# A change to a kernel

A Trainium2 kernel in Tile for eight cores. Each change is traced through the code before it is run; then its result is given, and at the end why.

## The inputs

From the reference program:

~~~python
D_MODEL = 1024
BATCH = 1
SEQ = 512
DEPTH = 1
LRU_WIDTH = 1024
LRU_HEADS = 16
LRU_HEAD_DIM = LRU_WIDTH // LRU_HEADS
LRU_CONV = 4
LRU_C = 8.0
HYENA_WIDTH = 1024
HYENA_ORDER = 2
HYENA_CONV = 3
FILTER_EMB = 33
FILTER_BANDS = (FILTER_EMB - 1) // 2
FILTER_HIDDEN = 64
DECAY_FAST = 0.3
DECAY_SLOW = 1.5
DECAY_TARGET = 1e-2
N_BRANCHES = 2
IN_COLS = 2 * LRU_WIDTH + (HYENA_ORDER + 1) * HYENA_WIDTH + N_BRANCHES * D_MODEL
N_EXPERTS = 16
CAPACITY_FACTOR = 2
D_FF_EXPERT = 2 * D_MODEL
EPS = 1e-6
kernel_name = "hybrid_rglru_hyena_ecmoe_encoder"
~~~

The reference program's inputs, by name, type and shape, before any split over the cores:

~~~text
x: bfloat16 [1, 512, 1024]
g_mix: bfloat16 [1, 1024]
w_in: bfloat16 [1, 1024, 7168]
conv_a_w: bfloat16 [1, 4, 1024]
conv_a_b: bfloat16 [1, 1024]
lru_w_r: bfloat16 [1, 2, 16, 64, 64]
lru_b_r: bfloat16 [1, 2, 1024]
lru_w_i: bfloat16 [1, 2, 16, 64, 64]
lru_b_i: bfloat16 [1, 2, 1024]
lru_lambda: bfloat16 [1, 2, 1024]
w_a_out: bfloat16 [1, 1024, 1024]
conv_b_w: bfloat16 [1, 3, 3072]
conv_b_b: bfloat16 [1, 3072]
filt_w1: bfloat16 [1, 33, 64]
filt_b1: bfloat16 [1, 64]
filt_w2: bfloat16 [1, 64, 64]
filt_b2: bfloat16 [1, 64]
filt_w3: bfloat16 [1, 64, 4096]
filt_freq: bfloat16 [1, 2, 64]
filt_bias: bfloat16 [1, 2, 1024]
w_b_out: bfloat16 [1, 1024, 1024]
w_o: bfloat16 [1, 1024, 1024]
g_ffn: bfloat16 [1, 1024]
w_router: bfloat16 [1, 1024, 16]
w_gate: bfloat16 [1, 16, 1024, 2048]
w_up: bfloat16 [1, 16, 1024, 2048]
w_down: bfloat16 [1, 16, 2048, 1024]
g_final: bfloat16 [1024]
~~~

## The kernel

This version passes the check below.

~~~python
import math
import ml_dtypes
import numpy as np
import concourse.bass as bass
from concourse import mybir
ALL = ("core_a", "core_b", "hbm")
BF = mybir.dt.bfloat16
FH = mybir.dt.float16
F32 = mybir.dt.float32
ACT = mybir.ActivationFunctionType
ALU = mybir.AluOpType
AX = mybir.AxisListType
EPS = 1e-6
SQ = 8.0
CONTIG = "R (a b) f -> S (R a) b f"
GROUPS = [list(range(8))]
XS = 64.0
DEPTH = 5
def input_shard_spec():
    return {
        "conv_a_w": (None, None, ALL),
        "conv_a_b": (None, ALL),
        "lru_w_r": (None, None, ALL, None, None),
        "lru_b_r": (None, None, ALL),
        "lru_w_i": (None, None, ALL, None, None),
        "lru_b_i": (None, None, ALL),
        "lru_lambda": (None, None, ALL),
        "filt_bias": (None, None, ALL),
        "w_a_out": (None, None, ALL),
        "w_b_out": (None, None, ALL),
        "w_o": (None, None, ALL),
        "w_gate": (None, ALL, None, None),
        "w_up": (None, ALL, None, None),
        "w_down": (None, ALL, None, None),
    }
def _consts():
    n = np.arange(512)
    ph = 2.0 * np.pi * (((2 * n[:, None] + 1) * (2 * n[None, :] + 1)) % 4096) / 4096.0
    dft = np.cos(ph).reshape(4, 128, 512).transpose(1, 0, 2).reshape(128, 2048).astype(np.float16)
    ident = np.eye(128).astype(np.float16)
    identx = (np.eye(128) * XS).astype(np.float16)
    identb = np.eye(128).astype(ml_dtypes.bfloat16)
    tri = (np.arange(128)[:, None] < np.arange(128)[None, :]).astype(np.float16)
    al = (np.pi * (2 * n + 1) / 2048.0).reshape(4, 128).T
    t = n.reshape(4, 128).T
    sgn = np.where(np.arange(128) % 2 == 0, 1.0, -1.0)[:, None]
    cf = np.concatenate(
        [np.cos(al) / 32.0, np.sin(al) / 32.0, -np.sin(al) / 32.0, -t / 511.0, sgn], 1
    ).astype(np.float32)
    cf2 = np.concatenate([np.eye(128), np.tile(np.arange(64)[None, :], (128, 1)), np.arange(128)[:, None] % 64], 1).astype(np.float32)
    tt = np.linspace(0.0, 1.0, 512)
    w = 2.0 * math.pi / 512 * n
    f = np.linspace(1e-4, 15, 16)
    z = np.concatenate([tt[:, None], np.cos(w[:, None] * f), -np.sin(w[:, None] * f)], 1)
    z = np.ascontiguousarray(np.concatenate([z, np.ones((512, 1))], 1).T).astype(np.float32)
    dl = np.abs(np.linspace(math.log(1e-2) / 1.5, math.log(1e-2) / 0.3, 1024)).astype(np.float32)
    dcy = np.exp(-tt[:, None] * dl[None, :])
    dcy = dcy.reshape(4, 128, 8, 128).transpose(2, 1, 0, 3).reshape(1024, 512).astype(np.float16)
    dstep = np.tile(np.exp(-dl / 511.0).reshape(8, 1, 128), (1, 64, 1)).reshape(512, 128).astype(np.float16)
    return dict(
        dec=dcy, dstep=dstep, dft=dft, ident=ident, identb=identb, tri=tri, cf=cf, cf2=cf2, z=z, identx=identx
    )
def kernel(tc, ins, outs):
    nc = tc.nc
    out = outs[0]
    cd = {k: nc.inline_tensor(a, name=f"cst_{k}") for k, a in _consts().items()}
    pid = nc.sync.partition_id()
    pidv = nc.vector.partition_id()
    with (
        tc.sbuf_pool(name="big", bufs=1) as bigp,
        tc.sbuf_pool(name="cst", bufs=1) as cp,
        tc.psum_pool(name="ps", bufs=8) as pp,
    ):
        def ps(shape=(128, 512), dt=F32):
            return pp.tile(list(shape), dt, name="ps")
        def big(kb, shape, dt, name):
            return bigp.tile(list(shape), dt, name=name, offset=int(kb * 1024))
        def sm(shape, dt, name):
            return cp.tile(list(shape), dt, name=name)
        S, A, P = nc.sync, nc.scalar, nc.gpsimd
        V, T = nc.vector, nc.tensor
        ET = mybir.EngineType
        with tc.manual_schedule(engines={ET.PE, ET.Activation, ET.DVE, ET.Pool, ET.SP}):
            x_sb = big(0, [128, 4, 1024], BF, "x_sb")
            xv = ins["x"][0].rearrange("(t p) d -> p t d", p=128)
            ident = sm([128, 128], FH, "ident")
            identb = sm([128, 128], BF, "identb")
            zt = big(30, [34, 512], F32, "zt")
            w1b = sm([34, 64], BF, "w1b")
            w2b = sm([65, 64], BF, "w2b")
            fqb = sm([65, 2, 64], BF, "fqb")
            prA = sm([16, 128], BF, "prA")
            prB = sm([32, 128], BF, "prB")
            cf = sm([128, 17], F32, "cf")
            pre = sm([128, 1], F32, "pre")
            zero = sm([128, 512], FH, "zero")
            tri = sm([128, 128], FH, "tri")
            identx = sm([128, 128], FH, "identx")
            iota = sm([128, 64], FH, "iota")
            cf2 = sm([128, 193], F32, "cf2")
            gfin = sm([128, 4, 32], BF, "gfin")
            nhalf = sm([128, 4], F32, "nhalf")
            V.memset(pre[:], 0.0)
            V.memset(zero[:], 0.0)
            V.memset(prA[:], 0.0)
            V.memset(prB[:], 0.0)
            w_in = big(16, [128, 7, 8, 128], BF, "w_in")
            wv = ins["w_in"][0].rearrange("(k p) (g c) -> p k g c", p=128, c=1024)
            def load_win(g):
                S.dma_start(out=w_in[:, g], in_=wv[:, :, g, bass.ds(pid * 128, 128)])
            own = lambda ap3: ap3[:, :, bass.ds(pid * 128, 128)]
            def warm(n):
                d = ps()
                for _ in range(n):
                    T.matmul(d[:], zero[:, 0:128], zero[:], start=True, stop=True)
            h1 = big(40, [65, 512], F32, "h1")
            h2 = big(42, [64, 513], FH, "h2")
            lwc = sm([128, 2, 2, 64], BF, "lwc")
            fb = sm([1, 256], BF, "fb")
            for t in range(4):
                S.dma_start(out=x_sb[:, t, :], in_=xv[:, t, :])
            load_win(2)
            A.dma_start(out=zt[:], in_=cd["z"][:, :])
            A.dma_start(out=w2b[0:64, :], in_=ins["filt_w2"][0])
            nc.scalar.activation(pre[:], pre[:], ACT.Sin)
            P.dma_start(out=fqb[:], in_=ins["filt_freq"][0:1].broadcast_to([65, 2, 64]))
            P.dma_start(out=w1b[0:33, :], in_=ins["filt_w1"][0])
            P.dma_start(out=w1b[33:34, :], in_=ins["filt_b1"][:, :])
            P.dma_start(out=w2b[64:65, :], in_=ins["filt_b2"][:, :])
            P.dma_start(out=ident[:], in_=cd["ident"][:, :])
            P.dma_start(out=prA[0:8, :], in_=ins["g_mix"][0].rearrange("(k p) -> k p", k=8))
            P.memset(nhalf[:], -0.5)
            P.memset(h1[64:65, :], 1.0)
            P.dma_start(out=prA[8:10, :], in_=ins["lru_lambda"][0])
            P.dma_start(out=cf[:], in_=cd["cf"][:, :])
            P.memset(h2[:, 512:513], 0.0)
            S.dma_start(
                out=prB[9:18, :],
                in_=ins["conv_b_w"][0].rearrange("k (g c) -> (k g) c", c=1024)[:, bass.ds(pid * 128, 128)],
            )
            S.dma_start(
                out=prB[18:21, :],
                in_=ins["conv_b_b"][0].rearrange("(g c) -> g c", g=3)[:, bass.ds(pid * 128, 128)],
            )
            load_win(0)
            S.dma_start(out=prB[0:4, :], in_=ins["conv_a_w"][0])
            S.dma_start(out=prB[4:5, :], in_=ins["conv_a_b"][:, :])
            dft = big(32, [128, 2, 4, 512], FH, "dft")
            S.dma_start(out=dft[:, 0].rearrange("p b c -> p (b c)"), in_=cd["dft"][:, :])
            S.dma_start(out=prB[5:7, :], in_=ins["lru_b_r"][0])
            S.dma_start(out=prB[7:9, :], in_=ins["lru_b_i"][0])
            w3b = sm([64, 4, 128], BF, "w3b")
            S.dma_start(out=w3b[:], in_=own(ins["filt_w3"][0].rearrange("h (q c) -> h q c", q=4)))
            dec = big(44, [128, 4, 128], FH, "dec")
            dstep = sm([64, 128], FH, "dstep")
            S.dma_start(out=dstep[:], in_=cd["dstep"][bass.ds(pid * 64, 64), :])
            S.dma_start(out=dec[:].rearrange("p t c -> p (t c)"), in_=cd["dec"][bass.ds(pid * 128, 128), :])
            for g in (3, 4, 1, 5, 6):
                load_win(g)
            wa = sm([128, 8, 128], BF, "wa")
            wb = sm([128, 8, 128], BF, "wb")
            wo = sm([128, 8, 128], BF, "wo")
            wr = sm([128, 16], BF, "wr")
            for tl, nm in ((wb, "w_b_out"), (wa, "w_a_out"), (wo, "w_o")):
                S.dma_start(out=tl[:], in_=ins[nm][0].rearrange("(p k) c -> p k c", p=128))
            S.dma_start(out=wr[:], in_=ins["w_router"][0, bass.ds(pid * 128, 128), :])
            S.dma_start(
                out=gfin[:],
                in_=ins["g_final"].rearrange("(h d) -> h d", h=4)[None, :, bass.ds(pid * 32, 32)].broadcast_to(
                    [128, 4, 32]
                ),
            )
            MAGIC = 12582912.0
            w1 = sm([34, 64], F32, "w1")
            w2 = sm([65, 64], F32, "w2")
            mu = [big(88, [64, 512], F32, "mu"), big(88, [64, 512], F32, "mu")]
            mv = [big(90, [64, 512], F32, "mv"), big(90, [64, 512], F32, "mv")]
            def reduce_arg(l, mps):
                V.tensor_scalar(mv[l][:], mps[:], MAGIC, MAGIC, op0=ALU.add, op1=ALU.subtract)
                V.tensor_tensor(mu[l][:], mps[:], mv[l][:], op=ALU.subtract)
            warm(9)
            V.scalar_tensor_tensor(w1[:], w1b[:], 1.0 / (2.0 * math.pi), fqb[0:34, 0], op0=ALU.mult, op1=ALU.mult)
            mp0 = ps((64, 512))
            T.matmul(mp0[:], w1[:], zt[:], start=True, stop=True)
            xnT = big(8, [128, 8, 512], FH, "xnT")
            ss = sm([128, 4], F32, "ss")
            rs = sm([128, 4], F32, "rs")
            xn = big(56, [128, 4, 1024], FH, "xn")
            jks = [big(64 + 2 * t, [128, 1024], BF, "jk") for t in range(4)]
            for t in range(3):
                nc.scalar.activation(jks[t][:], x_sb[:, t, :], ACT.Square, accum_out=ss[:, t : t + 1])
            pca = sm([128, 16], F32, "pca")
            warm(9)
            V.scalar_tensor_tensor(
                jks[3][:], x_sb[:, 3, :], 1.0, x_sb[:, 3, :], op0=ALU.mult, op1=ALU.mult, accum_out=ss[:, 3:4]
            )
            V.tensor_scalar(rs[:], ss[:], 1.0 / 1024, EPS, op0=ALU.mult, op1=ALU.add)
            P.tensor_tensor(rs[:], rs[:], nhalf[:], op=ALU.pow)
            for gi, nm in enumerate(("lru_w_r", "lru_w_i")):
                P.dma_start(out=lwc[:, gi], in_=ins[nm][0].rearrange("d h i j -> (h i) d j"))
            P.dma_start(out=fb[:], in_=ins["filt_bias"][0].rearrange("(a n) c -> a (n c)", a=1))
            V.tensor_copy(identb[:], ident[:])
            p_ps = ps((128, 16), BF)
            T.transpose(p_ps[:], prA[:], identb[0:16, 0:16])
            reduce_arg(0, mp0)
            V.scalar_tensor_tensor(w2[:], w2b[:], 1.0 / (2.0 * math.pi), fqb[:, 1], op0=ALU.mult, op1=ALU.mult)
            nc.scalar.activation(h1[0:64, :], mu[0][:], ACT.Sin, scale=6.283185)
            V.tensor_copy(pca[:], p_ps[:])
            tps = [ps((128, 2, 512), FH) for _ in range(4)]
            mp1 = ps((64, 512))
            for t in range(4):
                V.tensor_scalar(xn[:, t, :], x_sb[:, t, :], rs[:, t : t + 1], None, op0=ALU.mult)
                for k in range(8):
                    T.transpose(
                        tps[k // 2][:, k % 2, t * 128 : t * 128 + 128], xn[:, t, k * 128 : k * 128 + 128], ident[:]
                    )
                if t == 1:
                    T.matmul(mp1[:], w2[:], h1[:], start=True, stop=True)
            pc = sm([128, 32], F32, "pc")
            pb_ps = ps((128, 32), BF)
            T.transpose(pb_ps[:], prB[:], identb[0:32, 0:32])
            for k in range(8):
                if k in (2, 5, 7):
                    nc.scalar.activation(xnT[:, k, :], tps[k // 2][:, k % 2], ACT.Copy, scale=pca[:, k : k + 1])
                else:
                    V.tensor_scalar(xnT[:, k, :], tps[k // 2][:, k % 2], pca[:, k : k + 1], None, op0=ALU.mult)
                if k == 1:
                    V.tensor_scalar(mv[1][:], mp1[:], MAGIC, MAGIC, op0=ALU.add, op1=ALU.subtract)
                if k == 4:
                    V.tensor_tensor(mu[1][:], mp1[:], mv[1][:], op=ALU.subtract)
                if k == 5:
                    nc.scalar.activation(h2[:, 0:512], mu[1][:], ACT.Sin, scale=6.283185)
            V.tensor_copy(pc[:], pb_ps[:])
            hs = sm([128, 2], F32, "hs")
            hs2 = sm([128, 2], F32, "hs2")
            nc.scalar.activation(hs[:], pca[:, 8:10], ACT.Softplus, scale=-1.0)
            axp = sm([128, 515], FH, "axp")
            P.memset(axp[:, 0:2], 0.0)
            P.memset(axp[:, 514:515], 0.0)
            hyp = big(76, [128, 3, 514], FH, "hyp")
            P.memset(hyp[:, :, 0:1], 0.0)
            P.memset(hyp[:, :, 513:514], 0.0)
            lw = sm([128, 2, 2, 128], BF, "lw")
            P.memset(lw[:], 0.0)
            quart = sm([128, 1], F32, "quart")
            P.memset(quart[:], 0.25 / 256)
            xa = big(84, [128, 512], FH, "xa")
            z0 = big(80, [128, 512], FH, "z0")
            gx = big(72, [128, 2, 512], FH, "gx")
            gel = big(86, [128, 512], FH, "gel")
            gab = big(74, [128, 2, 512], FH, "gab")
            def proj(g):
                p = ps()
                for k in range(8):
                    T.matmul(p[:], w_in[:, g, k, :], xnT[:, k, :], start=(k == 0), stop=(k == 7))
                return p
            def convb_mm(i):
                p = ps()
                for k in range(3):
                    T.matmul(p[:], dg[:, 4 + 3 * k + i, :], hyp[:, i, k : k + 512], start=(k == 0), stop=(k == 2))
                return p
            def convb_out(i, p, dst):
                if i == 0:
                    nc.scalar.activation(dst, p[:], ACT.Identity, bias=pc[:, 18:19])
                else:
                    nc.scalar.activation(dst, p[:], ACT.Identity, bias=cb16[:, i : i + 1], scale=1.0 / 16)
            w3h = sm([64, 2, 2, 128], FH, "w3h")
            w3v = w3b[:].rearrange("h (n d) c -> h d n c", n=2)
            V.tensor_copy(w3h[:, 0], w3v[:, 0])
            V.tensor_tensor(w3h[:, 1], w3v[:, 1], dstep[:, None, :].broadcast_to([64, 2, 128]), op=ALU.mult)
            pq = big(48, [128, 2, 4, 256], FH, "pq")
            def fmm(t):
                fps = ps()
                fv = fps[:].rearrange("p (d n c) -> p d n c", d=2, n=2)
                for d in range(2):
                    T.matmul(fv[:, d], h2[:, t * 128 + d : t * 128 + d + 128], w3h[:, d], start=True, stop=True)
                return fv
            def fdve(t, fv):
                hd = big(52 + 2 * (t % 2), [128, 2, 2, 128], FH, "hd")
                V.tensor_tensor(hd[:], fv, dec[:, None, None, t, :].broadcast_to([128, 2, 2, 128]), op=ALU.mult)
                hdf = hd[:].rearrange("p d n c -> p d (n c)")
                if t == 0:
                    V.tensor_tensor(hdf[0:1, 0], hdf[0:1, 0], fb[:], op=ALU.add)
                V.tensor_tensor(pq[:, 0, t, :], hdf[:, 0], hdf[:, 1], op=ALU.add)
                V.tensor_tensor(pq[:, 1, t, :], hdf[:, 1], hdf[:, 0], op=ALU.subtract)
            def s_half(t):
                V.tensor_scalar(dft[:, 1, t, :], dft[:, 0, t, ::-1], cf[:, 16:17], None, op0=ALU.mult)
            dg = sm([128, 13, 128], BF, "dg")
            for j in (4, 7, 10, 0, 1, 2, 3, 5, 8, 11, 6, 9, 12):
                col = j if j < 4 else j + 5
                P.tensor_scalar(dg[:, j, :], identb[:], pc[:, col : col + 1], 1.0, op0=ALU.mult, op1=ALU.mult)
                if j == 10:
                    for hh in range(2):
                        r = slice(hh * 64, hh * 64 + 64)
                        P.tensor_copy(lw[r, :, :, r], lwc[r].rearrange("p g d j -> p d g j"))
            cb16 = sm([128, 3], F32, "cb16")
            hb = sm([128, 4], F32, "hb")
            for t in range(4):
                s_half(t)
            pp2 = proj(2)
            fv0, fv1 = fmm(0), fmm(1)
            nc.scalar.copy(hyp[:, 0, 1:513], pp2[:])
            fdve(0, fv0)
            pp0 = proj(0)
            fdve(1, fv1)
            fv2, fv3 = fmm(2), fmm(3)
            p = convb_mm(0)
            nc.scalar.copy(axp[:, 2:514], pp0[:])
            fdve(2, fv2)
            convb_out(0, p, z0[:])
            fdve(3, fv3)
            V.tensor_scalar(cb16[:], pc[:, 18:21], 1.0 / 16, None, op0=ALU.mult)
            V.tensor_scalar(hb[:], pc[:, 5:9], 0.5, None, op0=ALU.mult)
            V.tensor_scalar(hs2[:], hs[:], -8.0, None, op0=ALU.mult)
            V.tensor_scalar(hs[:], hs[:], -4.0, None, op0=ALU.mult)
            p = ps()
            for k in range(4):
                T.matmul(p[:], dg[:, k, :], axp[:, k : k + 512], start=(k == 0), stop=(k == 3))
            nc.scalar.activation(xa[:], p[:], ACT.Identity, bias=pc[:, 4:5])
            kre = big(68, [128, 4, 256], FH, "kre")
            kim = big(70, [128, 4, 256], FH, "kim")
            def spec(f):
                kp = ps()
                for a in range(2):
                    for t in range(4):
                        T.matmul(
                            kp[:, a * 256 : a * 256 + 256],
                            dft[:, a, t, f * 128 : f * 128 + 128],
                            pq[:, a, t, :],
                            start=(t == 0),
                            stop=(t == 3),
                        )
                return kp
            def rot(f, kp):
                k1 = big(92 + 2 * (f % 2), [128, 512], F32, "k1")
                nc.scalar.activation(k1[:, 0:256], kp[:, 0:256], ACT.Copy, scale=cf[:, f : f + 1])
                nc.scalar.activation(k1[:, 256:512], kp[:, 0:256], ACT.Copy, scale=cf[:, 4 + f : 5 + f])
                V.scalar_tensor_tensor(
                    kre[:, f, :], kp[:, 256:512], cf[:, 8 + f : 9 + f], k1[:, 0:256], op0=ALU.mult, op1=ALU.add
                )
                V.scalar_tensor_tensor(
                    kim[:, f, :], kp[:, 256:512], cf[:, f : f + 1], k1[:, 256:512], op0=ALU.mult, op1=ALU.add
                )
            def tr_z(zc):
                tps = ps((128, 512), FH)
                for t in range(4):
                    T.transpose(tps[:, t * 128 : t * 128 + 128], zc[:, t * 128 : t * 128 + 128], ident[:])
                zT = big(85, [128, 512], FH, "zT")
                V.tensor_copy(zT[:], tps[:])
                return zT
            def fwd(hf, zT):
                up_ = ps()
                for a in range(2):
                    for f in range(2):
                        for t in range(4):
                            T.matmul(
                                up_[:, a * 256 + f * 128 : a * 256 + f * 128 + 128],
                                dft[:, a, t, (2 * hf + f) * 128 : (2 * hf + f) * 128 + 128],
                                zT[:, t * 128 : t * 128 + 128],
                                start=(t == 0),
                                stop=(t == 3),
                            )
                return up_
            def fwd_out(hf, up_):
                u16 = big(88 + hf, [128, 2, 2, 128], FH, "u16")
                nc.scalar.copy(u16[:].rearrange("p a f c -> p (a f c)"), up_[:])
                return u16
            def spec_mul(n, hf, u16):
                kr = kre[:, None, 2 * hf : 2 * hf + 2, n * 128 : n * 128 + 128].broadcast_to([128, 2, 2, 128])
                ki = kim[:, None, 2 * hf : 2 * hf + 2, n * 128 : n * 128 + 128].broadcast_to([128, 2, 2, 128])
                ta = big(52 + hf, [128, 2, 2, 128], FH, "ta")
                tb = big(54 + hf, [128, 2, 2, 128], FH, "tb")
                y2 = big(90 + hf, [128, 2, 2, 128], FH, "y2")
                V.tensor_tensor(ta[:], u16[:], kr, op=ALU.mult)
                V.tensor_tensor(tb[:], u16[:, ::-1], ki, op=ALU.mult)
                V.tensor_tensor(y2[:, 0], ta[:, 0], tb[:, 0], op=ALU.add)
                V.tensor_tensor(y2[:, 1], ta[:, 1], tb[:, 1], op=ALU.subtract)
                return y2
            def inv(yp, hf, y2):
                for a in range(2):
                    for f in range(2):
                        T.matmul(
                            yp[:],
                            y2[:, a, f, :],
                            dft[:, a, 2 * hf + f, :],
                            start=(hf == 0 and a == 0 and f == 0),
                            stop=(hf == 1 and a == 1 and f == 1),
                        )
            aa = big(56, [128, 2, 512], F32, "aa")
            om = big(60, [128, 2, 512], F32, "om")
            ti = big(64, [128, 2, 512], FH, "ti")
            om16 = big(66, [128, 2, 512], FH, "om16")
            hsc = sm([128, 2, 512], FH, "hsc")
            def gate_mm(d, gi):
                gp = ps()
                T.matmul(gp[:], lw[:, d, gi, :], xa[:], start=True, stop=True)
                return gp
            def gate_out(gp, d, gi):
                nc.scalar.activation(
                    (aa, ti)[gi][:, d, :], gp[:], ACT.Tanh, scale=0.5, bias=hb[:, 2 * gi + d : 2 * gi + d + 1]
                )
            prC = sm([8, 128], BF, "prC")
            P.dma_start(out=tri[:], in_=cd["tri"][:, :])
            P.dma_start(out=identx[:], in_=cd["identx"][:, :])
            P.dma_start(out=cf2[:], in_=cd["cf2"][:, :])
            P.dma_start(out=prC[:], in_=ins["g_ffn"][0].rearrange("(k p) -> k p", k=8))
            zT = tr_z(z0)
            kp0 = spec(0)
            g00, g01 = gate_mm(0, 0), gate_mm(0, 1)
            kp1 = spec(1)
            g10, g11 = gate_mm(1, 0), gate_mm(1, 1)
            rot(0, kp0)
            gate_out(g00, 0, 0)
            gate_out(g10, 1, 0)
            u0 = fwd(0, zT)
            rot(1, kp1)
            u16a = fwd_out(0, u0)
            kp2 = spec(2)
            kp3 = spec(3)
            y2a = spec_mul(0, 0, u16a)
            rot(2, kp2)
            u1 = fwd(1, zT)
            rot(3, kp3)
            u16b = fwd_out(1, u1)
            pp3 = proj(3)
            gate_out(g01, 0, 1)
            gate_out(g11, 1, 1)
            y2b = spec_mul(0, 1, u16b)
            nc.scalar.copy(hyp[:, 1, 1:513], pp3[:])
            yp = ps()
            inv(yp, 0, y2a)
            p = convb_mm(1)
            inv(yp, 1, y2b)
            convb_out(1, p, gx[:, 0, :])
            for d in range(2):
                nc.scalar.activation(
                    om[:, d, :], aa[:, d, :], ACT.Exp, scale=hs2[:, d : d + 1], bias=hs2[:, d : d + 1]
                )
            V.tensor_scalar(ti[:], ti[:], 1.0, None, op0=ALU.add)
            xo = sm([128, 4, 128], FH, "xo")
            xoT = sm([128, 512], FH, "xoT")
            V.tensor_scalar(xo[:], x_sb[:, :, bass.ds(pidv * 128, 128)], 1.0 / XS, None, op0=ALU.mult)
            xps = ps((128, 512), FH)
            for t in range(4):
                T.transpose(xps[:, t * 128 : t * 128 + 128], xo[:, t, :], ident[:])
            V.tensor_copy(xoT[:], xps[:])
            V.tensor_copy(iota[:], cf2[:, 128:192])
            pg = sm([128, 8], F32, "pg")
            p_ps = ps((128, 8), BF)
            T.transpose(p_ps[:], prC[:], identb[0:8, 0:8])
            V.tensor_copy(pg[:], p_ps[:])
            wrf = sm([128, 16], F32, "wrf")
            V.tensor_scalar(wrf[:], wr[:], pg[:, bass.ds(pidv, 1)], None, op0=ALU.mult)
            z1 = big(81, [128, 512], FH, "z1")
            V.tensor_tensor(z1[:], yp[:], gx[:, 0, :], op=ALU.mult)
            pp4 = proj(4)
            zT = tr_z(z1)
            V.tensor_tensor(ti[:], ti[:], xa[:, None, :].broadcast_to([128, 2, 512]), op=ALU.mult)
            for d in range(2):
                nc.scalar.activation(
                    aa[:, d, :], aa[:, d, :], ACT.Exp, scale=hs[:, d : d + 1], bias=hs[:, d : d + 1]
                )
            V.tensor_scalar(om[:], om[:], 1.0, None, op0=ALU.min)
            u0 = fwd(0, zT)
            u1 = fwd(1, zT)
            nc.scalar.copy(hyp[:, 2, 1:513], pp4[:])
            nc.scalar.activation(om16[:], om[:], ACT.Sqrt, scale=-0.25 / 256, bias=quart[:])
            V.memset(om16[:, 0, 0:1], 0.5 / 16)
            V.memset(om16[:, 1, 511:512], 0.5 / 16)
            u16a = fwd_out(0, u0)
            u16b = fwd_out(1, u1)
            p = convb_mm(2)
            pp1 = proj(1)
            V.tensor_tensor(ti[:], ti[:], om16[:], op=ALU.mult)
            V.tensor_tensor_scan(hsc[:, 0, :], aa[:, 0, :], ti[:, 0, :], 0.0, op0=ALU.mult, op1=ALU.add)
            y2a = spec_mul(1, 0, u16a)
            y2b = spec_mul(1, 1, u16b)
            convb_out(2, p, gx[:, 1, :])
            nc.scalar.activation(gel[:], pp1[:], ACT.Gelu_apprx_tanh)
            V.tensor_tensor_scan(
                hsc[:, 1, ::-1], aa[:, 1, ::-1], ti[:, 1, ::-1], 0.0, op0=ALU.mult, op1=ALU.add
            )
            pp5 = proj(5)
            yp = ps()
            inv(yp, 0, y2a)
            inv(yp, 1, y2b)
            ua = big(83, [128, 512], FH, "ua")
            V.tensor_tensor(ua[:], hsc[:, 0, :], hsc[:, 1, :], op=ALU.add)
            V.tensor_tensor(ua[:], ua[:], gel[:], op=ALU.mult)
            ub = big(82, [128, 512], FH, "ub")
            ub_done = V.scalar_tensor_tensor(
                ub[:], yp[:], 1.0 / XS, gx[:, 1, :], op0=ALU.mult, op1=ALU.mult
            )
            nc.scalar.activation(gab[:, 0, :], pp5[:], ACT.Tanh, scale=0.5)
            pp6 = proj(6)
            nc.scalar.activation(gab[:, 1, :], pp6[:], ACT.Tanh, scale=0.5)
            V.tensor_scalar(gab[:], gab[:], 0.5, 0.5, op0=ALU.mult, op1=ALU.add)
            warm(6)
        def allgather_at(cc, sem, dst, src, pat="R p f -> S p R f"):
            sizes = {"b": 8} if "b" in pat else None
            return cc.remote_dma_broadcast_einops(dst, src, remote_sem=sem, repeat=pat, sizes=sizes)
        def allgather(dst, src, pat="R p f -> S p R f"):
            with tc.collective(replica_groups=GROUPS, shared_outs=[dst], sems=1) as cc:
                inc = allgather_at(cc, cc.sems[0], dst, src, pat)
                cc.wait_inc(cc.sems[0], inc, acquire=[dst])
        uaall = big(19 * 8, [128, 8, 512], FH, "uaall")
        uball = big(20 * 8, [128, 8, 512], FH, "uball")
        keys = []
        for e in range(2):
            for j in range(4):
                keys += [("g", e, j), ("u", e, j)]
        for c in range(4):
            keys += [("d", 0, c), ("d", 1, c)]
        blocks = list(range(12, 19)) + [5, 0, 6, 7, 8, 2, 4, 19, 20, 1] + [12, 13, 14, 15, 5, 0, 6]
        order = [(k, qt) for k in keys[:-2] for qt in range(4)] + [(k, qt) for qt in range(4) for k in keys[-2:]]
        chunks = {}
        inflight = []
        def dep(d, on, why):
            tc.add_manual_dep(
                d.ins,
                on.ins.name,
                mybir.DependencyInfo(mybir.DependencyClass.Sync, mybir.DependencyReason.DATA),
                reason=why,
            )
        def load_q(n, after=None):
            for _ in range(n):
                key, qt = order[len(inflight)]
                e = key[1]
                if qt == 0:
                    shape = [128, 16, 256] if key[0] == "d" else [128, 8, 512]
                    chunks[key] = big(8 * blocks[keys.index(key)], shape, BF, "wch")
                w = chunks[key]
                rows = w.shape[1] // 4
                if key[0] == "d":
                    src = ins["w_down"][0, e].rearrange("(j p) d -> p j d", p=128)
                    src = src[:, :, 256 * key[2] : 256 * key[2] + 256]
                else:
                    nm = "w_gate" if key[0] == "g" else "w_up"
                    src = ins[nm][0, e].rearrange("(k p) f -> p k f", p=128)[:, :, key[2] * 512 : key[2] * 512 + 512]
                part = slice(rows * qt, rows * qt + rows)
                d = S.dma_start(out=w[:, part], in_=src[:, part])
                if after is not None:
                    dep(d, after, "keep the queues free for an exchange")
                depth = DEPTH if len(inflight) < 80 else DEPTH - 1
                if len(inflight) >= depth:
                    dep(d, inflight[-depth], "bound the weights in flight")
                inflight.append(d)
        load_q(34)
        with tc.collective(replica_groups=GROUPS, shared_outs=[uaall[:], uball[:]], sems=2) as cc:
            inc_a = allgather_at(cc, cc.sems[0], uaall[:], ua[:], CONTIG)
            inc_b = allgather_at(cc, cc.sems[1], uball[:], ub[:], CONTIG)
            cc.wait_inc(cc.sems[0], inc_a, acquire=[uaall[:]])
            cc.wait_inc(cc.sems[1], inc_b, acquire=[uball[:]])
        load_q(6, ub_done)
        mg = big(87, [128, 512], FH, "mg")
        def mix(w, g):
            yps = ps()
            for k in range(8):
                T.matmul(yps[:], w[:, k, :], g[:, k, :], start=(k == 0), stop=(k == 7))
            return yps
        def warm_on(src, n):
            d = ps()
            for _ in range(n):
                T.matmul(d[:], src[:, 0:128], src[:], start=True, stop=True)
        m1 = big(88, [128, 512], F32, "t1")
        m2 = big(90, [128, 512], F32, "t2")
        ya = mix(wa, uaall)
        V.scalar_tensor_tensor(m1[:], ya[:], 16.0 / XS, gab[:, 0, :], op0=ALU.mult, op1=ALU.mult)
        warm_on(ub, 3)
        yb = mix(wb, uball)
        V.tensor_tensor(m2[:], yb[:], gab[:, 1, :], op=ALU.mult)
        mg_done = V.tensor_tensor(mg[:], m1[:], m2[:], op=ALU.add)
        mgall = big(8, [128, 8, 512], FH, "mgall")
        allgather(mgall[:], mg[:], CONTIG)
        load_q(7, mg_done)
        warm_on(mg, 12)
        x1T = big(80, [128, 512], F32, "x1T")
        sqT = big(82, [128, 512], FH, "sqT")
        epsb = sm([128, 1], F32, "epsb")
        V.memset(epsb[:], EPS / (XS * XS))
        onesh = sm([128, 1], FH, "onesh")
        V.memset(onesh[:], 1.0)
        lg = sm([128, 68], F32, "lg")
        x1s = big(84, [128, 512], FH, "x1s")
        with tc.manual_schedule(engines={ET.PE}):
            xT = ps()
            for k in range(8):
                T.matmul(xT[:], wo[:, k, :], mgall[:, k, :], start=(k == 0), stop=False)
            T.matmul(xT[:], ident[:], xoT[:], start=False, stop=True)
            V.tensor_copy(x1T[:], xT[:])
            nc.scalar.activation(sqT[:], xT[:], ACT.Square, scale=SQ)
            nc.scalar.activation(pre[:], sqT[:, 0:1], ACT.Exp, scale=0.0)
            xs = ps()
            lp = ps((128, 68))
            for t in range(4):
                o = xs[:, t * 128 : t * 128 + 128]
                for k in range(8):
                    T.matmul(o, mgall[:, k, t * 128 : t * 128 + 128], wo[:, k, :], start=(k == 0), stop=False)
                T.matmul(o, ident[:], xo[:, t, :], start=False, stop=True)
                if t == 0:
                    for q in range(4):
                        T.matmul(
                            lp[:, q * 17 : q * 17 + 16], x1T[:, q * 128 : q * 128 + 128], wrf[:], start=True, stop=True
                        )
                    for q in range(4):
                        T.matmul(
                            lp[:, q * 17 + 16 : q * 17 + 17], sqT[:, q * 128 : q * 128 + 128], onesh[:],
                            start=True, stop=True,
                        )
        lg_done = V.tensor_copy(lg[:], lp[:])
        lgall = big(85, [128, 8, 68], F32, "lgall")
        nc.scalar.copy(x1s[:], xs[:])
        x1all = big(24, [128, 8, 512], FH, "x1all")
        with tc.collective(replica_groups=GROUPS, shared_outs=[lgall[:], x1all[:]], sems=2) as cc:
            inc_a = allgather_at(cc, cc.sems[0], lgall[:], lg[:])
            inc_b = allgather_at(cc, cc.sems[1], x1all[:], x1s[:])
            cc.wait_inc(cc.sems[0], inc_a, acquire=[lgall[:]])
            cc.wait_inc(cc.sems[1], inc_b, acquire=[x1all[:]])
        load_q(21, lg_done)
        warm_on(x1s, 8)
        L = sm([128, 4, 17], F32, "L")
        with tc.manual_schedule(engines={ET.DVE, ET.Activation}):
            rstd = sm([128, 4], F32, "rstd")
            lgv = lgall[:].rearrange("p r (t e) -> p t e r", t=4)
            V.tensor_reduce(L[:, :, 16], lgv[:, :, 16], axis=AX.X, op=ALU.add)
            V.tensor_scalar(rstd[:], L[:, :, 16], 1.0 / (1024 * SQ * SQ), EPS / (XS * XS), op0=ALU.mult, op1=ALU.add)
            P.tensor_tensor(rstd[:], rstd[:], nhalf[:], op=ALU.pow)
            V.tensor_reduce(L[:, :, 0:16], lgv[:, :, 0:16], axis=AX.X, op=ALU.add)
            lr = sm([128, 4, 16], F32, "lr")
            mx = sm([128, 4], F32, "mx")
            V.tensor_reduce(mx[:], L[:, :, 0:16], axis=AX.X, op=ALU.max)
            V.tensor_tensor(lr[:], L[:, :, 0:16], mx[:, :, None].broadcast_to([128, 4, 16]), op=ALU.subtract)
            V.tensor_tensor(lr[:], lr[:], rstd[:, :, None].broadcast_to([128, 4, 16]), op=ALU.mult)
            nc.scalar.activation(lr[:], lr[:], ACT.Exp)
            V.tensor_reduce(mx[:], lr[:], axis=AX.X, op=ALU.add)
            V.reciprocal(mx[:], mx[:])
            af = sm([128, 4, 2], F32, "af")
            V.tensor_tensor(
                af[:], lr[:, :, bass.ds(pidv * 2, 2)], mx[:, :, None].broadcast_to([128, 4, 2]), op=ALU.mult
            )
        bsb = [big(88 + 2 * e, [128, 512], F32, "bsb%d" % e) for e in range(2)]
        gt = [big(72 + 4 * e, [128, 4, 512], FH, "gt%d" % e) for e in range(2)]
        eq = [big(80 + e, [128, 4, 128], FH, "eq%d" % e) for e in range(2)]
        oh = [sm([128, 4, 64], FH, "oh%d" % e) for e in range(2)]
        xe = [sm([128, 8, 64], FH, "xe%d" % e) for e in range(2)]
        hT = sm([128, 2, 16, 64], BF, "hT")
        cnt = sm([128, 4, 2], F32, "cnt")
        cv = sm([128, 4, 4], FH, "cv")
        cvT = sm([4, 512], FH, "cvT")
        cvall = sm([48, 512], FH, "cvall")
        xr = sm([128, 4, 4, 32], FH, "xr")
        xb = x1all[:].rearrange("p (c u) (t b k) -> p u b c t k", u=2, t=4, b=4)
        def bcast(e):
            bs = []
            for a in range(2):
                b = ps((128, 256))
                for t in range(2):
                    T.matmul(
                        b[:, t * 128 : t * 128 + 128],
                        af[:, 2 * a + t, e : e + 1].broadcast_to([128, 128]),
                        cf2[:, 0:128],
                        start=True,
                        stop=True,
                    )
                bs.append(b)
            return bs
        def beats(e, js):
            for j in js:
                a = af[:, j, e : e + 1]
                if j > 0:
                    V.tensor_scalar(gt[e][:, j, 0 : 128 * j], bsb[e][:, 0 : 128 * j], a, None, op0=ALU.is_lt)
                if j < 3:
                    n1 = 128 * (j + 1)
                    V.tensor_scalar(gt[e][:, j, n1:], bsb[e][:, n1:], a, None, op0=ALU.is_le)
        def signs(e):
            for j in range(4):
                nc.scalar.activation(
                    eq[e][:, j], bsb[e][:, 128 * j : 128 * j + 128], ACT.Sign, scale=-1.0, bias=af[:, j, e : e + 1]
                )
        def diag(e):
            V.tensor_tensor(eq[e][:], eq[e][:], tri[:, None, :].broadcast_to([128, 4, 128]), op=ALU.add)
            V.tensor_scalar(eq[e][:], eq[e][:], 0.0, None, op0=ALU.is_gt)
        def count(e):
            cps = ps((128, 4))
            for t in range(4):
                others = [j for j in range(4) if j != t]
                for j in others:
                    T.matmul(
                        cps[:, t : t + 1], gt[e][:, j, t * 128 : t * 128 + 128], onesh[:],
                        start=(j == others[0]), stop=False,
                    )
                T.matmul(cps[:, t : t + 1], eq[e][:, t, :], onesh[:], start=False, stop=True)
            return cps
        def onehot(e, cps):
            for t in range(4):
                V.tensor_scalar(
                    oh[e][:, t, :], iota[:], cps[:, t : t + 1], rstd[:, t : t + 1],
                    op0=ALU.is_equal, op1=ALU.mult,
                )
            V.tensor_copy(cnt[:, :, e], cps[:])
        def gather(e):
            gs = []
            for hf in range(2):
                g = ps((128, 256))
                for r4 in range(4):
                    for t in range(4):
                        T.matmul(
                            g[:, r4 * 64 : r4 * 64 + 64],
                            x1all[:, hf * 4 + r4, t * 128 : t * 128 + 128],
                            oh[e][:, t, :],
                            start=(t == 0),
                            stop=(t == 3),
                        )
                gs.append(g)
            return gs
        def evac(e, gs):
            for hf in range(2):
                V.tensor_tensor(
                    xe[e][:, 4 * hf : 4 * hf + 4, :],
                    gs[hf][:].rearrange("p (r c) -> p r c", r=4),
                    pg[:, 4 * hf : 4 * hf + 4, None].broadcast_to([128, 4, 64]),
                    op=ALU.mult,
                )
        def gate_up(e, j):
            pts = []
            for kind in ("g", "u"):
                pt = ps((128, 256))
                w = chunks[(kind, e, j)]
                for f in range(4):
                    for k in range(8):
                        T.matmul(
                            pt[:, f * 64 : f * 64 + 64], w[:, k, f * 128 : f * 128 + 128], xe[e][:, k, :],
                            start=(k == 0), stop=(k == 7),
                        )
                pts.append(pt)
            sg = big(92 + j % 2, [128, 256], F32, "sg")
            nc.scalar.activation(sg[:], pts[0][:], ACT.Silu)
            return sg, pts[1]
        def hidden(e, j, sg, up_):
            V.tensor_tensor(
                hT[:, e, 4 * j : 4 * j + 4, :].rearrange("p f c -> p (f c)"), sg[:], up_[:], op=ALU.mult
            )
        def combine_mm(r):
            rows = []
            for base in (0, 32):
                b = ps()
                for e in range(2):
                    k = base + 2 * r + e
                    T.matmul(
                        b[e * 64 : e * 64 + 64, :],
                        ident[base : base + 16, k : k + 1].broadcast_to([16, 64]),
                        cvall[base : base + 16, :],
                        start=True,
                        stop=True,
                    )
                rows.append(b)
            return rows
        gate_last = []
        def combine_weights(r, rows):
            gate = big(94 + r % 2, [128, 512], FH, "gate")
            nc.scalar.copy(gate[:], rows[1][:])
            gate_last[:] = [gate]
            V.scalar_tensor_tensor(
                pall[:, r, :], rows[0][:], cf2[:, 192:193], gate[:], op0=ALU.is_equal, op1=ALU.mult
            )
        with tc.manual_schedule(engines={ET.PE, ET.DVE, ET.Activation}):
            b0 = bcast(0)
            nc.scalar.copy(bsb[0][:, 0:256], b0[0][:])
            V.tensor_copy(bsb[0][:, 256:512], b0[1][:])
            b1 = bcast(1)
            warm_on(x1s, 7)
            signs(0)
            for a in range(2):
                nc.scalar.copy(bsb[1][:, 256 * a : 256 * a + 256], b1[a][:])
            beats(0, range(4))
            diag(0)
            c0 = count(0)
            signs(1)
            beats(1, (0, 1))
            onehot(0, c0)
            warm_on(x1s, 3)
            g0 = gather(0)
            beats(1, (2,))
            evac(0, g0)
            beats(1, (3,))
            diag(1)
            load_q(26)
            s0 = gate_up(0, 0)
            c1 = count(1)
            onehot(1, c1)
            hidden(0, 0, *s0)
            s1 = gate_up(0, 1)
            g1 = gather(1)
            for c in range(4):
                V.tensor_copy(
                    xr[:, :, c],
                    xb[:, bass.ds((pidv & 4) >> 2, 1), bass.ds(pidv & 3, 1), c].rearrange("p u b t k -> p (u b t) k"),
                )
            V.tensor_copy(cv[:, :, 0:2], cnt[:])
            V.tensor_copy(cv[:, :, 2:4], af[:])
            hidden(0, 1, *s1)
            evac(1, g1)
            tps = ps((4, 512), FH)
            for t in range(4):
                T.transpose(tps[:, t * 128 : t * 128 + 128], cv[:, t, :], ident[:])
            nc.scalar.copy(cvT[:], tps[:])
            with tc.collective(replica_groups=GROUPS, shared_outs=[cvall[:]], sems=2) as cc:
                incs = [
                    allgather_at(
                        cc, cc.sems[q], cvall[32 * q : 32 * q + 16], cvT[2 * q : 2 * q + 2], "R p f -> S (R p) f"
                    )
                    for q in range(2)
                ]
                for q in range(2):
                    cc.wait_inc(cc.sems[q], incs[q], acquire=[cvall[32 * q : 32 * q + 16]])
            for j in (2, 3):
                hidden(0, j, *gate_up(0, j))
            pall = big(24, [128, 8, 512], FH, "pall")
            for j in range(4):
                sj = gate_up(1, j)
                rows = [combine_mm(r) for r in (2 * j, 2 * j + 1)]
                hidden(1, j, *sj)
                for r in (0, 1):
                    combine_weights(2 * j + r, rows[r])
            nc.scalar.activation(pre[:], gate_last[0][:, 0:1], ACT.Sqrt, scale=0.0, bias=epsb[:, 0:1])
        CW = (96, 32)
        ye = [big(78, [128, 8, 96], BF, "ye0"), big(79.5, [128, 8, 32], BF, "ye1")]
        yeall = [sm([128, 8, w], BF, "yeall%d" % w) for w in CW]
        yo = [[sm([128, w + 2], F32, "yo%d%d" % (w, a)) for a in range(2)] for w in CW]
        yoall = [
            [big(56 + 6.25 * h + (3.125, 1.125)[h] * a, [128, 8, w + 2], F32, "yoall%d%d" % (h, a)) for a in range(2)]
            for h, w in enumerate(CW)
        ]
        yout = big(80, [128, 4, 1024], BF, "yout")
        def start_combine(h):
            fs = []
            for a in range(2):
                f = ps((128, 2 * CW[h]))
                T.matmul(
                    f[:].rearrange("p (t c) -> p t c", t=2),
                    identx[:],
                    xr[:].rearrange("p t c k -> p t (c k)")[:, 2 * a : 2 * a + 2, 96 * h : 96 * h + CW[h]],
                    start=True,
                    stop=False,
                )
                fs.append(f)
            return fs
        dm = ps()
        def filler(n):
            for _ in range(n):
                T.matmul(dm[:], zero[:, 0:128], zero[:], start=True, stop=True)
        def down(yps, c, e, jj):
            T.matmul(
                yps[e * 64 : e * 64 + 64, :],
                hT[:, e, jj, :],
                chunks[("d", e, c)][:, jj, :],
                start=(jj == 0),
                stop=(jj == 15),
            )
        def combine(h, fs, pieces=(0, 1)):
            w = CW[h]
            for a in pieces:
                f = fs[a]
                for t in range(2):
                    for r in range(8):
                        T.matmul(
                            f[:, t * w : t * w + w],
                            pall[:, r, (2 * a + t) * 128 : (2 * a + t) * 128 + 128],
                            yeall[h][:, r, :],
                            start=False,
                            stop=(t == 1 and r == 7),
                        )
                sq = big(88 + 2 * h + a, [128, 2 * w], FH, "sq")
                for t in range(2):
                    part = slice(t * w, t * w + w)
                    nc.scalar.activation(
                        sq[:, part], f[:, part], ACT.Square, scale=1.0 / XS, accum_out=yo[h][a][:, w + t : w + t + 1]
                    )
                V.scalar_tensor_tensor(
                    yo[h][a][:, 0:w].bitcast(FH).rearrange("p (t c) -> p t c", t=2),
                    f[:].rearrange("p (t c) -> p t c", t=2),
                    1.0 / XS,
                    gfin[:].rearrange("p c k -> p (c k)")[:, None, 96 * h : 96 * h + w].broadcast_to([128, 2, w]),
                    op0=ALU.mult,
                    op1=ALU.mult,
                )
        with tc.manual_schedule(engines={ET.PE, ET.DVE, ET.Activation}):
            def column_mm(c, y, js):
                for jj in js:
                    for e in range(2):
                        down(y, c, e, jj)
            def column_out(c, y):
                dst = ye[0][:, :, 32 * c : 32 * c + 32] if c < 3 else ye[1][:]
                if c == 2:
                    return V.tensor_copy(dst, y[:].rearrange("p (r k) -> p r k", r=8))
                return nc.scalar.copy(dst, y[:].rearrange("p (r k) -> p r k", r=8))
            for c in range(3):
                y = ps((128, 256))
                column_mm(c, y, range(16))
                ye_done = column_out(c, y)
            load_q(2, ye_done)
            flat = [yoall[h][a][:] for h in range(2) for a in range(2)]
            with tc.collective(
                replica_groups=GROUPS, shared_outs=[yeall[0][:], yeall[1][:], *flat], sems=6
            ) as cc:
                def spread(h):
                    inc = cc.remote_dma_broadcast_einops(
                        yeall[h][:], ye[h][:].rearrange("p r f -> p (r f)"), remote_sem=cc.sems[h],
                        rearrange="R p (S f) -> S p R f", sizes={"f": CW[h]},
                    )
                    cc.wait_inc(cc.sems[h], inc, acquire=[yeall[h][:]])
                def collect(h, a):
                    sem = cc.sems[2 + 2 * h + a]
                    inc = allgather_at(cc, sem, yoall[h][a][:], yo[h][a][:])
                    cc.wait_inc(sem, inc, acquire=[yoall[h][a][:]])
                spread(0)
                f0 = start_combine(0)
                y3 = ps((128, 256))
                column_mm(3, y3, range(12))
                combine(0, f0)
                column_mm(3, y3, range(12, 16))
                column_out(3, y3)
                collect(0, 0)
                spread(1)
                f1 = start_combine(1)
                collect(0, 1)
                filler(1)
                combine(1, f1)
                collect(1, 0)
                collect(1, 1)
        with tc.manual_schedule(engines={ET.DVE, ET.Activation}):
            f2 = sm([128, 2, 2, 2], F32, "f2")
            def stat(h, a):
                V.tensor_reduce(
                    f2[:, a, h], yoall[h][a][:, :, CW[h] : CW[h] + 2].rearrange("p r t -> p t r"), axis=AX.X, op=ALU.add
                )
            def root(a):
                stat(1, a)
                V.tensor_tensor(fr[a][:], f2[:, a, 0], f2[:, a, 1], op=ALU.add)
            def inverse(a):
                nc.scalar.activation(fr[a][:], fr[a][:], ACT.Sqrt, scale=1.0 / 1024, bias=epsb[:, 0:1])
                V.reciprocal(fr[a][:], fr[a][:])
            def store(tile, c0=0, c1=1024):
                S.dma_start(
                    out=out[0].rearrange("(t p) d -> p t d", p=128)[:, tile, c0:c1], in_=yout[:, tile, c0:c1]
                )
            def scaled(a, t, h, b0, b1):
                tile, w = 2 * a + t, CW[h]
                dst = yout[:, tile, 768 * h : 768 * h + 8 * w].rearrange("p (c r k) -> p r c k", r=8, k=32)
                src = yoall[h][a][:, :, 0:w].bitcast(FH).rearrange("p r (t c k) -> p t r c k", t=2, k=32)[:, t]
                if h == 1:
                    nc.scalar.activation(dst[:, :, b0:b1], src[:, :, b0:b1], ACT.Copy, scale=fr[a][:, t : t + 1])
                else:
                    V.tensor_scalar(dst[:, :, b0:b1], src[:, :, b0:b1], fr[a][:, t : t + 1], None, op0=ALU.mult)
            def tile_out(a, t):
                scaled(a, t, 0, 0, 3)
                scaled(a, t, 1, 0, 1)
                store(2 * a + t)
            fr = [sm([128, 2], F32, "fr%d" % a) for a in range(2)]
            for a in range(2):
                stat(0, a)
            root(0)
            inverse(0)
            scaled(0, 0, 0, 0, 2)
            store(0, 0, 512)
            scaled(0, 0, 0, 2, 3)
            scaled(0, 0, 1, 0, 1)
            store(0, 512, 1024)
            root(1)
            tile_out(0, 1)
            inverse(1)
            tile_out(1, 0)
            tile_out(1, 1)
~~~

## The check

Each version is built for the chip and then run in the instruction-level simulator with its race detector on. The run must end, and the outputs must be finite and agree with the reference within bounds. A version can fail by a data race, a semaphore race, a deadlock, NaN or inf, wrong values, a read of memory that it has not written, or a refusal by the build. The simulator fills memory that was never written with NaN and refuses most reads of bytes that still belong to an earlier tile. Tile gives a tile its slot at its first write; tiles of one tag take their slots in the order in which the code first writes them, while other ready work may be reordered; a deadlock over slots is found when the kernel is built.

## Change 1, to the kernel above

~~~diff
--- before.py
+++ after.py
@@ -873,9 +873,14 @@
                 sq = big(88 + 2 * h + a, [128, 2 * w], FH, "sq")
                 for t in range(2):
                     part = slice(t * w, t * w + w)
-                    nc.scalar.activation(
-                        sq[:, part], f[:, part], ACT.Square, scale=1.0 / XS, accum_out=yo[h][a][:, w + t : w + t + 1]
-                    )
+                    total = yo[h][a][:, w + t : w + t + 1]
+                    if h == 0:
+                        nc.scalar.activation(sq[:, part], f[:, part], ACT.Square, scale=1.0 / XS, accum_out=total)
+                    else:
+                        V.scalar_tensor_tensor(
+                            sq[:, part], f[:, part], 1.0 / (XS * XS), f[:, part],
+                            op0=ALU.mult, op1=ALU.mult, accum_out=total,
+                        )
                 V.scalar_tensor_tensor(
                     yo[h][a][:, 0:w].bitcast(FH).rearrange("p (t c) -> p t c", t=2),
                     f[:].rearrange("p (t c) -> p t c", t=2),
@@ -916,8 +921,10 @@
                 spread(0)
                 f0 = start_combine(0)
                 y3 = ps((128, 256))
-                column_mm(3, y3, range(12))
-                combine(0, f0)
+                column_mm(3, y3, range(8))
+                combine(0, f0, (0,))
+                column_mm(3, y3, range(8, 12))
+                combine(0, f0, (1,))
                 column_mm(3, y3, range(12, 16))
                 column_out(3, y3)
                 collect(0, 0)
@@ -935,11 +942,17 @@
                     f2[:, a, h], yoall[h][a][:, :, CW[h] : CW[h] + 2].rearrange("p r t -> p t r"), axis=AX.X, op=ALU.add
                 )
             def root(a):
-                stat(1, a)
-                V.tensor_tensor(fr[a][:], f2[:, a, 0], f2[:, a, 1], op=ALU.add)
+                V.tensor_reduce(
+                    f2[:, a, 1], yoall[1][a][:, :, CW[1] : CW[1] + 2].rearrange("p r t -> p t r"), axis=AX.X, op=ALU.add
+                )
             def inverse(a):
-                nc.scalar.activation(fr[a][:], fr[a][:], ACT.Sqrt, scale=1.0 / 1024, bias=epsb[:, 0:1])
-                V.reciprocal(fr[a][:], fr[a][:])
+                for t in range(2):
+                    nc.scalar.activation(
+                        fr[a][:, t : t + 1], f2[:, a, 1, t : t + 1], ACT.Sqrt, scale=1.0 / 1024,
+                        bias=f2[:, a, 0, t : t + 1],
+                    )
+                for t in range(2):
+                    V.reciprocal(fr[a][:, t : t + 1], fr[a][:, t : t + 1])
             def store(tile, c0=0, c1=1024):
                 S.dma_start(
                     out=out[0].rearrange("(t p) d -> p t d", p=128)[:, tile, c0:c1], in_=yout[:, tile, c0:c1]
@@ -959,6 +972,9 @@
             fr = [sm([128, 2], F32, "fr%d" % a) for a in range(2)]
             for a in range(2):
                 stat(0, a)
+                V.tensor_scalar(
+                    f2[:, a, 0], f2[:, a, 0], 1.0 / 1024, EPS / (XS * XS), op0=ALU.mult, op1=ALU.add
+                )
             root(0)
             inverse(0)
             scaled(0, 0, 0, 0, 2)
~~~

### Trace

1. The hunks in order.
 - Hunk 1, `combine`: for h == 1 the sum of squares moves from `nc.scalar.activation(... ACT.Square ...)` to `V.scalar_tensor_tensor` with `f[:, part]` twice. It touches the PSUM tile `f`, `sq` (SBUF, at 88 + 2h + a) and column `w + t` of `yo[1][a]`.
 - Hunk 2: `column_mm(3, y3, range(12)); combine(0, f0)` becomes 8 steps, piece 0, 4 steps, piece 1. It touches the banks of `f0[0]`, `f0[1]` and `y3`.
 - Hunk 3: `root` drops its add, and `inverse` takes the add as a bias, one column at a time. It touches `f2`, `fr[a]` and `epsb`.
 - Hunk 4: after `stat(0, a)` an in-place `tensor_scalar` on `f2[:, a, 0]`.

2. Hunk 1, shapes and arithmetic. For h = 1, w = 32, so `f` is `ps((128, 64))`, `part` is 0:32 and then 32:64, and `sq` is [128, 64] fp16, 128 bytes. `total` is column 32 for t = 0 and 33 for t = 1 of a [128, 34] fp32 tile. The old value was (f/64)² summed. The new one is (f · 1/4096) · f summed, which is the same number. Do the bytes of the result tile overlap? `yo[h][a][:, 0:w].bitcast(FH)` covers columns 0 to 31 in fp32 units, so columns 32 and 33 are separate. The accumulator is fp32, and `jks[3]` already takes a narrow product with an fp32 `accum_out` through the same instruction form and ops. That closes the numeric side.

3. Hunk 1, operand legality. Where does `f` live? `start_combine` has `f = ps((128, 2 * CW[h]))`, and `ps` draws from `tc.psum_pool(name="ps", bufs=8)`. The new call is `V.scalar_tensor_tensor(sq[:, part], f[:, part], 1.0 / (XS * XS), f[:, part], ...)`. The first tensor input is PSUM, the scalar is an immediate, and the second tensor input is PSUM as well. The Trainium skill's "PSUM — Partial Sum Buffer" page limits a VectorE instruction to one tensor input from PSUM. With two, the chip reads the second as zeros and raises no error.
 Do the exemptions apply? Pointer scalars are exempt, but here the second `f` is a tensor of 32 columns. The match/find pairs are exempt, but this is neither. That both inputs name the same bytes is not listed as an exemption.
 The other VectorE calls with a PSUM input keep the second tensor in SBUF. In `combine_weights`, `gate` is first copied out by `nc.scalar.copy(gate[:], rows[1][:])`, then paired with `rows[0]`. In `hidden`, `sg` is SBUF and `up_` PSUM. In `rot`, `k1` is SBUF beside `kp`. In `onehot`, the PSUM operand is a pointer scalar, `cps[:, t : t + 1]`. The `jks[3]` call repeats one tensor, but it is `x_sb`, in SBUF. No printed line therefore sets a precedent for two PSUM tensors, and this suspicion stays open as a fault.

4. What follows if it were let through with zeros. For a = 0, t = 0: each product is f/4096 · 0 = 0, so `total` = 0. `yoall[1][a][:, r, 32:34]` is then 0 for all eight ranks. `f2[:, a, 1]` becomes 0, and `inverse` forms sqrt(0 + `f2[:, a, 0]`), which holds only the 96 of each rank's 128 columns. The root is about sqrt(0.75) = 0.87 of the true one and the output about 15 per cent too large. That would be finite and wrong. Whether the builder rejects the operand pair is not in the printed lines. The rule is visible from the operands' memory alone, so a build check on it is the natural place to meet it.

5. Hunk 1, neighbours on the engine. After the two new calls comes the existing `V.scalar_tensor_tensor` that reads `f` and `gfin`. All three are on VectorE, and `sq` has no later reader. In-order issue alone does not make a dependent read safe, but no later VectorE instruction reads what these write. `collect(1, a)` reads `yo[1][a]`; both its writers are tracked tile accesses, and Tile generates the semaphores. With ScalarE no longer reading this bank, its pairings with TensorE and VectorE in it disappear. No race arises here.

6. Hunk 2. `start_combine(0)` opens `f0[0]` and `f0[1]` with `start=True, stop=False`; `y3` opens at jj = 0. Each is its own tile from an eight-bank pool. Run: jj 0–7 into `y3`, then 2 × 8 matmuls into `f0[0]`, jj 8–11, then 16 matmuls into `f0[1]`, then jj 12–15 with stop at 15. Could a start flag clear another group's bits? After the first `y3` step no `start=True` is issued until `column_mm` ends, and the tiles do not share a bank. First writes in the pool keep their order `f0[0]`, `f0[1]`, `y3`. `yeall[0]` is awaited in `spread(0)` for both pieces, and `pieces=(0,)` indexes `fs[0]` correctly. The interleave holds.

7. Hunks 3 and 4. `f2` is [128, 2, 2, 2], indexed a, h, t. For a = 0 and a = 1, `stat(0, a)` writes `f2[:, a, 0]`, then the new `tensor_scalar` makes it sum/1024 + EPS/XS². `root(a)` writes `f2[:, a, 1]`. `inverse` computes sqrt(`f2[:, a, 1, t]`/1024 + `f2[:, a, 0, t]`), algebraically the old sqrt((s0 + s1)/1024 + eps). The bias is a [128, 1] fp32 SBUF operand, which ACTIVATE takes. Is `fr[a]` read before it is written? The ACTIVATE writes column t first, then the reciprocal rewrites it, and `scaled` reads `fr[a][:, t : t + 1]` after both in code order. The name `fr` is bound before the first call. `epsb` keeps its use in the warming `ACT.Sqrt`. Nothing fails here.

8. Weighing. Hunks 2, 3 and 4 close on their own lines. The new VectorE instruction with two PSUM tensor inputs breaks a stated operand rule on every schedule and at each of its four uses, so no ordering avoids it. It would be met first as the build refusing the operand. If the builder lets it by, the second input reads as zeros and the normalisation is finite but wrong, as in step 4. A simulator that simply squares `f` would pass it, which is the residual chance. The forecast is a refusal at build, with wrong values as the second possibility.

Verdict before the run: the build refuses it (chance of passing: 17 in 100).

### Result

The version was refused by the build.

~~~text
AssertionError: scalar_tensor_tensor: in0 and in1 cannot both be in PSUM; an instruction reads at most one non-scalar input from PSUM (copy one to SBUF first)
~~~

## Trying a fix

Step 3 found this fault. The message's in0 and in1 are both `f[:, part]` in the new `h == 1` call of `V.scalar_tensor_tensor`. A repair can give one factor from SBUF; `sq`, already private to the call, can hold it while the sum stays on VectorE.

~~~diff
--- before.py
+++ after.py
@@ -872,4 +872,6 @@
                         )
                 sq = big(88 + 2 * h + a, [128, 2 * w], FH, "sq")
+                if h == 1:
+                    V.tensor_scalar(sq[:], f[:], 1.0 / XS, None, op0=ALU.mult)
                 for t in range(2):
                     part = slice(t * w, t * w + w)
@@ -879,5 +881,5 @@
                     else:
                         V.scalar_tensor_tensor(
-                            sq[:, part], f[:, part], 1.0 / (XS * XS), f[:, part],
+                            sq[:, part], f[:, part], 1.0 / XS, sq[:, part],
                             op0=ALU.mult, op1=ALU.mult, accum_out=total,
                         )
~~~

The square becomes (f / 64) times an fp16 copy of f / 64, with one PSUM and one SBUF tensor. No space is added, since the product overwrites its own factor element by element. The copy's rounding is about one part in 2048, small in the sum. The risks are a refusal of the exact in-place operand, or a fault in the root or interleave hunks that the build stop hid; both look small. Chance of passing: 90 in 100.

The patched version passed the check.

The run confirms that one PSUM and one SBUF tensor pass the build and that the results stay within bounds; the patched version was not run on a chip. The patch cures the fault and keeps the sum of squares on VectorE. It gives up the fp32 precision of one factor and adds a VectorE pass over `f` before the squares. Putting the square back on ScalarE would also remove the second PSUM input, but it would take back hunk 1. Hunks 2 to 4 passed together with it.

## Why change 1 failed

The deciding rule is that a VectorE instruction takes at most one tensor input from PSUM. The Trainium skill's PSUM page gives it, and the builder asserts it. Before the change, `ACT.Square` took `f` once, as a single input on ScalarE, so no second PSUM tensor existed.

The build refuses this version, so no program exists and nothing reaches a chip.

The trace in hindsight. The forecast was right. Step 3 decided it, by following `f` back to its pool and testing the exemptions. The refusal settles the doubt left open in steps 4 and 8, whether the builder checks the pair: it does, so the zero-read result of step 4 and the run in which the simulator simply squares `f` never came about. The patched version keeps the changes that steps 6 and 7 closed, and its pass supports those closings under the simulator only.

To carry over. For any VectorE instruction with two tensor inputs, check which memory each input lives in: at most one may be in PSUM, and neither pointer scalars nor the inputs of the match/find pairs count. The same PSUM slice passed as both inputs still counts as two PSUM inputs.
